# A change to a kernel

A Trainium2 kernel in raw Bass for eight cores. Each change is traced through the code before it is run; then its result is given, and at the end why.

## The inputs

From the reference program:

~~~python
D_MODEL = 1024
BATCH = 8
SEQ = 2048
DEPTH = 2
DEC_BATCH = 128
DEC_SEQ = 8
PAST_LEN = 16384
D_MIX = D_MODEL
D_A = D_MIX // 2
A_HEADS = 8
A_HEAD_DIM = D_A // A_HEADS
CHUNK = 128
D_B = D_MIX // 4
CONV_B = 31
D_C = D_MIX - D_A - D_B
CONV_C = 3
D_IN = 2 * D_A + 2 * D_B + 3 * D_C
D_FF = 4 * D_MODEL
EPS = 1e-6
def setup_inputs(seed: int = 0) -> dict:
    key = jax.random.key(seed)
    ks = jax.random.split(key, 24)
    nrm = lambda k, shp, sc: jax.random.normal(k, shp, jnp.float32) * sc
    return {
        "x_prompt": nrm(ks[0], (BATCH, SEQ, D_MODEL), 1.0),
        "x_sample": nrm(ks[1], (DEC_BATCH, DEC_SEQ, D_MODEL), 1.0),
        "state_conv_b": nrm(ks[2], (DEPTH, DEC_BATCH, CONV_B - 1, D_B), 0.5),
        "state_conv_c": nrm(ks[3], (DEPTH, DEC_BATCH, CONV_C - 1, D_C), 0.5),
        "norm1_g": 1.0 + nrm(ks[4], (DEPTH, D_MODEL), 0.02),
        "w_in": nrm(ks[5], (DEPTH, D_MODEL, D_IN), D_MODEL ** -0.5),
        "a_ln_g": 1.0 + nrm(ks[6], (DEPTH, D_A), 0.02),
        "a_ln_b": nrm(ks[7], (DEPTH, D_A), 0.02),
        "a_ws": nrm(ks[8], (DEPTH, A_HEADS, CHUNK, CHUNK), CHUNK ** -0.5),
        "a_bias": 1.0 + nrm(ks[9], (DEPTH, A_HEADS, CHUNK), 0.02),
        "b_conv_w": nrm(ks[10], (DEPTH, CONV_B, D_B), CONV_B ** -0.5),
        "b_conv_b": nrm(ks[11], (DEPTH, D_B), 0.02),
        "b_ln_g": 1.0 + nrm(ks[12], (DEPTH, D_B), 0.02),
        "b_ln_b": nrm(ks[13], (DEPTH, D_B), 0.02),
        "c_conv_w": nrm(ks[14], (DEPTH, CONV_C, D_C), CONV_C ** -0.5),
        "w_out": nrm(ks[15], (DEPTH, D_MIX, D_MODEL), D_MIX ** -0.5),
        "norm2_g": 1.0 + nrm(ks[16], (DEPTH, D_MODEL), 0.02),
        "w_ff1": nrm(ks[17], (DEPTH, D_MODEL, D_FF), D_MODEL ** -0.5),
        "w_ff2": nrm(ks[18], (DEPTH, D_FF, D_MODEL), D_FF ** -0.5),
        "norm_f_g": 1.0 + nrm(ks[19], (D_MODEL,), 0.02),
    }
~~~

## The kernel

This version passes the check below. Parts that the changes do not touch are left out, as marked.

~~~python
import numpy as np
from contextlib import ExitStack
import concourse.bass as bass
import concourse.mybir as mybir
from concourse.bass_utils import run_bass_kernel_spmd
F32 = mybir.dt.float32
BF16 = mybir.dt.bfloat16
AF = mybir.ActivationFunctionType
ALU = mybir.AluOpType
D = 1024
DA = 512
DB = 256
# ... lines 13 to 15 left out
L = 2
TP = 2048
TS = 128
T = TP + TS
# ... lines 20 to 22 left out
NM = 18
PIECES = [(0, 0, 2), (0, 2, 4), (0, 6, 6), (0, 12, 5), (1, 0, 6), (1, 6, 6), (1, 12, 5)]
NK = len(PIECES)
FLY = [p[0] for p in PIECES]
FT0 = [p[1] for p in PIECES]
NTF = [p[2] for p in PIECES]
NBLK = 4
# ... lines 30 to 34 left out
def ly(m):
    return m // 9
def isamp(m):
    return m % 9 == 8
def nt(m):
    return 1 if isamp(m) else 2
def TI(m):
    return 17 * (m // 9) + 2 * (m % 9)
def tile0(m):
    return 2 * (m % 9)
def halos(m):
    return m + 1 - m // 9
def qn1(m):
    return 0 if m == 0 else 2 * m - 1
def qn2(m):
    return 2 * m + 2 if m < NM - 1 else 2 * NM - 1
NSEQ = [nt(0)] + [n for m in range(NM) for n in ([nt(m + 1)] if m + 1 < NM else []) + [nt(m)]]
def NC(q):
    return sum(NSEQ[:q])
def groups1(k):
    n = NTF[k]
    return [(0, n)] if n <= 2 else [(0, (n + 1) // 2), ((n + 1) // 2, n // 2)]
# ... lines 57 to 77 left out
    return sum(1 for i in range(k + 1) if t < NTF[i])
# ... lines 79 to 92 left out
    return sum(NTF[i] for i in range(k) if FLY[i] == L - 1) + t
# ... lines 94 to 106 left out
        units = stage_units(k)
# ... lines 108 to 116 left out
def units_at(m, pos):
    return PLACE.get(m * len(POS) + POS.index(pos), [])
class Sems:
    pass
def build_nc():
    nc = bass.Bass("TRN2", target_bir_lowering=False)
    def din(name, shape):
        return nc.dram_tensor(name, list(shape), F32, kind="ExternalInput").ap()
    def dout(name, shape):
        return nc.dram_tensor(name, list(shape), F32, kind="ExternalOutput").ap()
# ... lines 127 to 135 left out
    b_conv_w = din("b_conv_w", [L, 31, DB])
    b_conv_b = din("b_conv_b", [L, DB])
    b_ln_g = din("b_ln_g", [L, DB])
    b_ln_b = din("b_ln_b", [L, DB])
    c_conv_w = din("c_conv_w", [L, 3, DC])
    w_out = din("w_out", [L, D, D])
    norm2_g = din("norm2_g", [L, D])
    w_ff1 = din("w_ff1", [L, D, DFF])
    w_ff2 = din("w_ff2", [L, DFF, D])
    norm_f_g = din("norm_f_g", [D])
    y_o = dout("y", [T, D])
    ncbp_o = dout("ncb_p", [L, 30, DB])
    nccp_o = dout("ncc_p", [L, 2, DC])
    ncbs_o = dout("ncb_s", [L, NQ * 30, DB])
    nccs_o = dout("ncc_s", [L, NQ * 2, DC])
# ... lines 151 to 157 stand in the diff
    with ExitStack() as es:
        def sb(name, shape, dt):
            return es.enter_context(nc.sbuf_tensor(name, list(shape), dt))
        def sem(name):
            return es.enter_context(nc.semaphore(name))
        Win = sb("Win", [128, 8, DIN], BF16)
        Wout = sb("Wout", [128, 8, D], BF16)
        W = [sb("W%d" % i, [128, 8, 512], BF16) for i in range(4)]
        XF = sb("XF", [128, 6, D], F32)
        h2T = sb("h2T", [128, 6, 8, 128], BF16)
        aT = sb("aT", [128, 8, 768], BF16)
        XM = [sb("XM%d" % i, [128, 2, D], F32) for i in range(2)]
# ... lines 170 to 176 stand in the diff
        CX = sb("CX", [128, 2, 258], F32)
        acc = sb("acc", [128, 2, 256], F32)
        tcp = sb("tcp", [128, 512], F32)
        th = sb("th", [128, 512], F32)
        wsT = sb("wsT", [128, 8, 128], BF16)
        BD = sb("BD", [128, 8, 128], BF16)
        BB = sb("BB", [128, 4, 128], F32)
        ident = sb("ident", [128, 128], F32)
        cA = sb("cA", [128, 128], F32)
        cB = sb("cB", [128, 36], F32)
        GS = sb("GS", [128, 2, NQ, 38], F32)
# ... lines 188 to 194 stand in the diff
        nst = sb("nst", [128, 2, 3, 2], F32)
        vst = sb("vst", [128, 2, 10], F32)
        yst = sb("yst", [128, 2, 10], F32)
        fst = sb("fst", [128, 2, 3], F32)
        ps = [es.enter_context(nc.psum_tensor("ps%d" % i, [128, 512], F32)) for i in range(8)]
        rl = [rlt[:, i * 384:(i + 1) * 384] for i in range(3)]
# ... lines 201 to 210 stand in the diff
        wsT1 = XF[:, 2, 0:512].bitcast(BF16).rearrange("p (h s) -> p h s", h=8)
        BD1 = XF[:, 2, 512:1024].bitcast(BF16).rearrange("p (h s) -> p h s", h=8)
# ... lines 213 to 241 left out
        S = Sems()
        S.cst = sem("cst")
        S.wm = [sem("wm0"), sem("wm1")]
        S.bias = [sem("bias0"), sem("bias1")]
        S.win = [sem("win%d" % i) for i in range(7)]
        S.wout = sem("wout")
        S.w = [sem("w%d" % i) for i in range(4)]
        S.xml = [sem("xml0"), sem("xml1")]
        S.lnl = sem("lnl")
        S.hst = sem("hst")
        S.gfl = sem("gfl")
        S.h2l = [sem("h2l0"), sem("h2l1")]
        S.gb = [sem("gb0"), sem("gb1")]
        S.xfl = [sem("xfl%d" % i) for i in range(6)]
        S.setl = sem("setl")
        S.xms = [sem("xms0"), sem("xms1")]
        S.hds = sem("hds")
        S.xfs = [sem("xfs%d" % i) for i in range(6)]
        S.spill = sem("spill")
        S.sto = sem("sto")
        S.stp = sem("stp")
        S.ovs = sem("ovs")
        S.consts = sem("consts")
        S.selm = sem("selm")
        S.tril = sem("tril")
        S.p_cst = sem("p_cst")
        S.d_cst = sem("d_cst")
        S.p_ws = sem("p_ws")
        S.a_ws = sem("a_ws")
        S.p_sel = sem("p_sel")
        S.a_sel = sem("a_sel")
        S.p_bd = sem("p_bd")
        S.d_bd = sem("d_bd")
        S.p_rs = sem("p_rs")
        S.d_bb = sem("d_bb")
        S.p_hl = sem("p_hl")
        S.a_hl = sem("a_hl")
        S.a_sq = sem("a_sq")
# ... lines 280 to 287 stand in the diff
        S.p_a = sem("p_a")
        S.p_v = sem("p_v")
        S.p_u = sem("p_u")
        S.p_b = sem("p_b")
        S.p_sp = sem("p_sp")
        S.a_tcp = sem("a_tcp")
        S.a_th = sem("a_th")
        S.a_gv = sem("a_gv")
        S.a_u = sem("a_u")
        S.d_cxh = sem("d_cxh")
        S.d_cx = sem("d_cx")
        S.d_gh = sem("d_gh")
        S.d_g = sem("d_g")
        S.d_cc = sem("d_cc")
        S.d_yc = sem("d_yc")
        S.d_vs = sem("d_vs")
        S.o_vr = sem("o_vr")
        S.d_vn = sem("d_vn")
        S.d_vo = sem("d_vo")
        S.d_mix = sem("d_mix")
        S.d_ya = sem("d_ya")
        S.d_tap = sem("d_tap")
        S.p_ct = sem("p_ct")
        S.d_ys = sem("d_ys")
        S.o_yr = sem("o_yr")
        S.d_yt = sem("d_yt")
        S.p_yb = sem("p_yb")
        S.a_yb = sem("a_yb")
        S.p_wo = sem("p_wo")
        S.d_wo = sem("d_wo")
        S.a_sc = sem("a_sc")
        S.p_st = sem("p_st")
        S.a_st = sem("a_st")
        S.p_sp8 = sem("p_sp8")
        S.a_sp8 = sem("a_sp8")
        S.p_f1 = sem("p_f1")
        S.a_rl = sem("a_rl")
        S.a_f = sem("a_f")
        S.p_f2 = sem("p_f2")
        S.d_x = sem("d_x")
        S.a_zs = sem("a_zs")
        S.o_ze = sem("o_ze")
        S.o_zr = sem("o_zr")
        S.d_y = sem("d_y")
        NHL = 5
        NSS = 5
# ... lines 334 to 338 left out
        def sync_engine(sp):
            def load_x(m):
                s = m % 2
                if m >= 2:
                    sp.wait_ge(S.xms[s], 16 * (m // 2))
                    sp.wait_ge(S.d_xn, NC(qn2(m - 2) + 1))
                if m == 10:
                    sp.wait_ge(S.d_vo, 3)
                t0, n = tile0(m), nt(m)
# ... lines 348 to 356 left out
                if isamp(m):
                    sp.dma_start(out=XM[s][:, 1, 0:512], in_=a_ln_g[ly(m):ly(m) + 1, :].partition_broadcast(128)).then_inc(S.lnl, 16)
                    sp.dma_start(out=XM[s][:, 1, 512:1024], in_=a_ln_b[ly(m):ly(m) + 1, :].partition_broadcast(128)).then_inc(S.lnl, 16)
            def load_hist(m):
# ... lines 361 to 363 left out
                l = ly(m)
# ... lines 365 to 370 left out
            def store_x(m):
                s, t0, n = m % 2, tile0(m), nt(m)
                sp.wait_ge(S.d_wo, 2 * TI(m + 1))
# ... lines 374 to 390 stand in the diff
            def load_xf(k):
                if k == 0:
# ... lines 393 to 395 left out
                for t in range(NTF[k]):
                    if k > 0 and slotuse(t, k - 1) > 0:
                        sp.wait_ge(S.xfs[t], 16 * slotuse(t, k - 1))
                    r = (FT0[k] + t) * 128
                    sp.dma_start(out=XF[:, t, :], in_=xm[FLY[k]][r:r + 128, :]).then_inc(S.xfl[t], 16)
            def store_tile(k, t):
                r = (FT0[k] + t) * 128
                if FLY[k] < L - 1:
# ... lines 404 to 408 left out
            def units(us):
                for (k, b, kind, i) in us:
                    if kind == 1 and b == NBLK - 1 and i == n1u(k) - 1 and k + 1 < NK and len(groups1(k + 1)) > 1:
                        load_h2(k + 1, 0)
                    if kind == 2 and b == NBLK - 1 and i >= NTF[k]:
                        store_tile(k, i - NTF[k])
                        if i == 2 * NTF[k] - 1 and k + 1 < NK:
                            load_xf(k + 1)
# ... lines 417 to 423 left out
            def reload():
                sp.wait_ge(S.spill, 16 * 3)
                sp.wait_ge(S.p_sp, 2 * 9)
                sp.wait_ge(S.d_ya, 2 * 9)
# ... lines 428 to 435 left out
            def store_states(l):
                n = NSS * l
                for s4 in range(4):
                    sp.wait_ge(S.a_st, n + s4 + 1)
                    sp.dma_start(out=ncbs_o[l, s4 * 120:(s4 + 1) * 120, :], in_=so[0:120, s4, :]).then_inc(S.sto, 16)
                sp.wait_ge(S.a_st, n + 5)
# ... lines 442 to 451 left out
            for l in range(L):
                sp.dma_start(out=Wm[l][:, :, :], in_=a_ws[l].rearrange("h t s -> t h s")).then_inc(S.wm[l], 16)
                for hh in range(8):
# ... lines 455 to 460 stand in the diff
            load_gb(0, 1)
            def second_norm(m):
                store_h(m)
                k = ending(m)
                if k is not None:
                    if k == 0 or len(groups1(k)) == 1:
                        load_h2(k, 0)
                    if len(groups1(k)) > 1:
                        load_h2(k, 1)
            for m in range(NM):
                load_hist(m)
                if m == 8:
                    sp.wait_ge(S.d_xn, NC(qn1(8) + 1))
                    load_gb(1, 0)
                if m == 10:
                    sp.wait_ge(S.d_xn, NC(qn2(8) + 1))
# ... lines 477 to 483 left out
                for pos in ("N2", "A5", "A6", "A7", "A8"):
                    units(units_at(m, pos))
# ... lines 486 to 492 stand in the diff
                    sp.dma_start(out=gfb[:], in_=norm_f_g.unsqueeze(0).partition_broadcast(128)).then_inc(S.gfl, 16)
                if m == 8:
                    reload()
                if isamp(m):
                    store_prompt_states(ly(m))
                for pos in ("K", "C1", "C2"):
                    units(units_at(m, pos))
# ... lines 500 to 502 left out
                if isamp(m):
                    store_states(ly(m))
                units(units_at(m, "D"))
# ... lines 506 to 512 left out
            sp.wait_ge(S.sto, 16 * NSS * L)
            sp.wait_ge(S.stp, 16 * 2 * L)
            sp.wait_ge(S.ovs, 16 * L)
        def tensor_engine(pe):
            def proj(m, b, j, off):
                n = 128 * nt(m)
                col = WCOL[j][0] + off
                ins = None
                for k in range(8):
                    ins = pe.matmul(ps[b][:, (off // 128) % 2 * n:((off // 128) % 2 + 1) * n], lhsT=Win[:, k, col:col + 128],
                                    rhs=hT[:, k, :n], start=(k == 0), stop=(k == 7))
# ... lines 524 to 530 stand in the diff
                proj(m, 5, 0, 128).then_inc(S.p_g, 1)
            def a2(m):
                pe.wait_ge(S.win[1], 32 * (ly(m) + 1))
                if m > 0:
                    pe.wait_ge(S.d_ya, 2 * m)
                proj(m, 6, 1, 0)
                proj(m, 6, 1, 128).then_inc(S.p_a, 1)
            def a3(m):
                pe.wait_ge(S.win[2], 32 * (ly(m) + 1))
                if m > 0:
                    pe.wait_ge(S.d_wo, 2 * TI(m))
                proj(m, 4, 2, 0)
                proj(m, 4, 2, 128).then_inc(S.p_c, 1)
            def a4(m):
                pe.wait_ge(S.win[3], 32 * (ly(m) + 1))
# ... lines 546 to 548 left out
            def av(m, tt):
                if tt == 0:
                    pe.wait_ge(S.win[4], 32 * (ly(m) + 1))
# ... lines 552 to 554 left out
                for k in range(8):
                    ins = pe.matmul(ps[4 + tt][:], lhsT=hT[:, k, tt * 128:(tt + 1) * 128], rhs=Win[:, k, 512:1024], start=(k == 0),
                                    stop=(k == 7))
                ins.then_inc(S.p_v, 1)
# ... lines 559 to 568 stand in the diff
                pe.wait_ge(S.win[6], 32 * (ly(m) + 1))
                pe.wait_ge(S.a_gv, TI(m) + 1)
                proj(m, 4, 6, 0)
                proj(m, 4, 6, 128).then_inc(S.p_b, 1)
            def spatial(m):
                pe.wait_ge(S.d_vn, TI(m + 1))
# ... lines 575 to 580 left out
                R = BD if isamp(m) else wsT
                for i in range(2):
                    if i == 0:
                        pe.wait_ge(S.a_gv, TI(m + 1))
                        pe.wait_ge(S.d_cx, m + 1)
                    else:
                        pe.wait_ge(S.a_u, 2 * m + 1)
                    for blk in (2 * i, 2 * i + 1):
                        for tt in range(nt(m)):
                            o = (blk % 2) * 256 + tt * 128
                            for h2 in range(2):
                                h = 2 * blk + h2
# ... lines 593 to 632 stand in the diff
                ins.then_inc(S.p_sp8, 1)
                pe.wait_ge(S.a_sp8, 2 * l + 1)
                for c in range(2):
                    ins = pe.transpose(ps[4][0:2, c * 128:(c + 1) * 128], CX[:, c, 256:258], ident[:])
# ... lines 637 to 646 stand in the diff
                    ins.then_inc(S.p_ct, 1)
# ... lines 648 to 653 stand in the diff
                    pe.wait_ge(S.a_sp8, 2 * (ly(m) + 1))
                for c in range(2):
                    for tt in range(nt(m)):
                        ins = pe.transpose(ps[4][:, c * n + tt * 128:c * n + (tt + 1) * 128], yt[:, tt, c * 128:(c + 1) * 128], ident[:])
                    ins.then_inc(S.p_yb, 1)
            def wo(m):
                pe.wait_ge(S.wout, 64 * (ly(m) + 1))
                pe.wait_ge(S.d_yc, m + 1)
                pe.wait_ge(S.d_ya, 2 * (m + 1))
                pe.wait_ge(S.a_yb, 2 * (m + 1))
                for tt in range(nt(m)):
                    for half in range(2):
                        if tt == 0 and half == 1 and m + 1 < NM:
                            pe.wait_ge(S.a_th, m + 2)
                        if tt == 1 and half == 0 and m + 1 < NM:
                            pe.wait_ge(S.d_g, m + 2)
# ... lines 670 to 673 left out
            def states(m):
                n = NSS * ly(m)
                pe.wait_ge(S.a_sc, 4 * (ly(m) + 1))
                pe.wait_ge(S.d_yt, TI(m + 1))
                if m + 1 < NM:
                    pe.wait_ge(S.d_g, m + 2)
                for s4 in range(4):
                    if s4 >= 2:
                        pe.wait_ge(S.a_st, n + s4 - 1)
                    for c in range(2):
                        ins = pe.transpose(ps[6 + s4 % 2][0:120, c * 128:(c + 1) * 128], [tcp, th][c][:, s4 * 120:(s4 + 1) * 120], ident[:])
                    ins.then_inc(S.p_st, 1)
                pe.wait_ge(S.a_st, n + 3)
                for c in range(2):
                    ins = pe.transpose(ps[6][0:32, c * 128:(c + 1) * 128], [tcp, th][c][:, 480:512], ident[:])
                ins.then_inc(S.p_st, 1)
            def setup(l):
# ... lines 691 to 695 left out
                for hg in range(2):
                    for j in range(4):
                        ins = pe.transpose(ps[2 + hg][:, j * 128:(j + 1) * 128], Wm[l][:, hg * 4 + j, :], ident[:])
# ... lines 699 to 705 stand in the diff
                                        stop=True)
                    ins.then_inc(S.p_sel, 1)
# ... lines 708 to 719 left out
            def f1(k, b, i):
                u = b1(k) + b * n1u(k) + i
                uh, j, hc = unit1(k, b, i)
                t0, n_t = groups1(k)[j]
# ... lines 724 to 730 stand in the diff
                    pe.wait_ge(S.a_sel, 4)
                    pe.wait_ge(S.d_bb, 8)
                n = 128 * n_t
                for c in range(8):
                    ins = pe.matmul(ps[u % 2][:, 0:n], lhsT=W[uh][:, c, hc % 4 * 128:(hc % 4 + 1) * 128], rhs=h2T[:, t0:t0 + n_t, c, :],
# ... lines 736 to 751 left out
            def units(us):
                for (k, b, kind, i) in us:
                    if kind == 1:
# ... lines 755 to 766 stand in the diff
                if m == 0:
                    setup(0)
                a3(m)
                units(units_at(m, "A3"))
                a4(m)
# ... lines 772 to 779 stand in the diff
                if nt(m) == 2:
                    av(m, 1)
# ... lines 782 to 785 left out
                units(units_at(m, "A8"))
                a9(m)
# ... lines 788 to 795 stand in the diff
                units(units_at(m, "A1"))
                if m + 1 < NM:
                    a2(m + 1)
                units(units_at(m, "A2"))
                hist(m)
                if isamp(m):
# ... lines 802 to 808 left out
                if isamp(m):
                    states(m)
# ... lines 811 to 823 stand in the diff
                ins.then_inc(S.a_sq, 1)
# ... lines 825 to 849 stand in the diff
                if m > 0:
                    act.wait_ge(S.d_yc, m)
                act.activation(out=th[:, :n], in_=ps[5][:, :n], func=AF.Tanh, scale=0.5).then_inc(S.a_th, 1)
            def a3(m):
                n = 256 * nt(m)
# ... lines 855 to 858 left out
                if m == 9:
                    act.wait_ge(S.p_st, NSS)
                act.activation(out=tcp[:, :n], in_=ps[4][:, :n], func=AF.Copy).then_inc(S.a_tcp, 1)
            def av(m, tt):
                act.wait_ge(S.p_v, TI(m) + tt + 1)
                if m > 0:
                    act.wait_ge(S.d_vn, TI(m))
                if m == 9:
                    act.wait_ge(S.ovs, 16)
                act.activation(out=gv[:, tt, :], in_=ps[4 + tt][:], func=AF.Gelu_apprx_tanh).then_inc(S.a_gv, 1)
            def au(m, j):
# ... lines 870 to 876 stand in the diff
                i = hl_of(m)
                if i is None:
                    return
                act.wait_ge(S.p_hl, hl_count(m) + 1)
                for c in range(2):
                    if i < 4:
                        act.activation(out=GS[:, c, i * 4:(i + 1) * 4, 0:30],
                                       in_=ps[4][:, c * 128:c * 128 + 120].rearrange("p (q t) -> p q t", q=4), func=AF.Copy,
                                       scale=2.0).then_inc(S.a_hl, 1)
                    else:
                        act.activation(out=CXS[:, c, :, 0:2], in_=q3(ps[4][:, c * 128:c * 128 + 32]), func=AF.Copy).then_inc(S.a_hl, 1)
            def c2(m):
                n = 128 * nt(m)
                if m > 0:
                    act.wait_ge(S.p_wo, 2 * TI(m))
                if m == 9:
                    act.wait_ge(S.sto, 16 * NSS)
                act.wait_ge(S.p_yb, 2 * m + 2)
                for c in range(2):
                    act.activation(out=cat[:, 4 + c, :n], in_=ps[4][:, c * n:(c + 1) * n], func=AF.Silu, scale=blg(ly(m), c),
# ... lines 897 to 903 stand in the diff
                act.activation(out=xnf[0:2, 256:512], in_=ps[4][0:2, 0:256], func=AF.Copy).then_inc(S.a_sp8, 1)
            def states(m):
                n = NSS * ly(m)
                act.wait_ge(S.p_yb, 2 * (m + 1))
                act.wait_ge(S.d_g, min(m + 2, NM))
                act.wait_ge(S.d_cx, m + 1)
                act.wait_ge(S.p_wo, 2 * TI(m + 1))
                for c in range(2):
                    act.activation(out=q3([tcp, th][c][:, 0:480]), in_=GS[:, c, :, 8:38], func=AF.Copy).then_inc(S.a_sc, 1)
                    act.activation(out=q3([tcp, th][c][:, 480:512]), in_=CXS[:, c, :, 8:10], func=AF.Copy).then_inc(S.a_sc, 1)
                for s4 in range(4):
                    act.wait_ge(S.p_st, n + s4 + 1)
                    act.activation(out=so[0:120, s4, :], in_=ps[6 + s4 % 2][0:120, 0:256], func=AF.Copy, scale=0.5
                                   ).then_inc(S.a_st, 1)
                act.wait_ge(S.p_st, n + 5)
                act.activation(out=hst[0:32, :], in_=ps[6][0:32, 0:256], func=AF.Copy).then_inc(S.a_st, 1)
            def setup(l):
                for hg in range(2):
                    act.wait_ge(S.p_ws, 2 * l + hg + 1)
                    act.activation(out=WSL[l][:, hg * 4:(hg + 1) * 4, :], in_=ps[2 + hg][:].rearrange("p (c t) -> p c t", c=4),
                                   func=AF.Copy).then_inc(S.a_ws, 1)
                for hg in range(2):
# ... lines 926 to 928 left out
                    act.activation(out=tmx[hg], in_=ps[hg][0:8, :], func=AF.Copy).then_inc(S.a_sel, 1)
# ... lines 930 to 942 left out
            def square(k, b, i):
                u = b1(k) + b * n1u(k) + i
                uh, j, hc = unit1(k, b, i)
                t0, n_t = groups1(k)[j]
                if uh == 0 and hc == 0 and k + b > 0:
                    pk, pb = (k, b - 1) if b > 0 else (k - 1, NBLK - 1)
                    act.wait_ge(S.p_f2, b2(pk) + (pb * 2 + 1) * NTF[pk] + min(t0 + n_t, NTF[pk]))
                act.wait_ge(S.a_rl, u + 1)
                act.activation(out=aT[:, hc, t0 * 128:(t0 + n_t) * 128], in_=rl[u % 3][:, :128 * n_t], func=AF.Square).then_inc(S.a_f, 1)
# ... lines 952 to 961 left out
            def units(us):
                for (k, b, kind, i) in us:
                    if kind == 1:
                        f1(k, b, i)
# ... lines 966 to 972 stand in the diff
                    setup(0)
                a3(m)
                units(units_at(m, "A3"))
# ... lines 976 to 983 stand in the diff
                if nt(m) == 2:
                    av(m, 1)
# ... lines 986 to 990 left out
                    n1s(m + 1)
# ... lines 992 to 999 stand in the diff
                units(units_at(m, "A1"))
                units(units_at(m, "A2"))
                hist(m)
                if isamp(m):
# ... lines 1004 to 1008 left out
                if isamp(m):
                    states(m)
                units(units_at(m, "D"))
# ... lines 1012 to 1018 stand in the diff
            taps = [0]
            def tap(m):
                l = ly(m)
                n = 128 * nt(m)
                i = taps[0] - 62 * m
                k, c = i // 2, i % 2
                if isamp(m):
# ... lines 1026 to 1028 left out
                if i == 0:
                    dve.wait_ge(S.d_g, m + 1)
                    if isamp(m):
# ... lines 1032 to 1034 left out
                    if m > 0:
                        dve.wait_ge(S.p_ct, TI(m))
# ... lines 1037 to 1046 left out
            def norm_x(m, q, i):
                dve.wait_ge(S.o_rs, q + 1)
                dve.wait_ge(S.gb[i], 16 * (ly(m) + 1))
                for tt in range(nt(m)):
                    dve.scalar_tensor_tensor(out=xn[:, tt, :], in0=XM[m % 2][:, tt, :], scalar=nst[:, q % 2, 2, tt:tt + 1], in1=gb[i][:],
                                             op0=ALU.mult, op1=ALU.mult).then_inc(S.d_xn, 1)
# ... lines 1053 to 1074 left out
            def glu(m):
# ... lines 1076 to 1080 left out
                else:
                    dve.wait_ge(S.d_g, m)
# ... lines 1083 to 1095 left out
                ins.then_inc(S.d_g, 1)
# ... lines 1097 to 1104 left out
            def convc(m):
# ... lines 1106 to 1112 left out
                dve.wait_ge(S.d_g, m + 1)
                if m == 9:
                    dve.wait_ge(S.p_st, NSS)
                for k in range(3):
                    for c in range(2):
                        i = 6 * m + 2 * k + c
                        if isamp(m):
# ... lines 1120 to 1128 left out
            def vnorm(m):
                for tt in range(nt(m)):
                    v = TI(m) + tt
# ... lines 1132 to 1138 stand in the diff
                    l = ly(m)
                    x = XM[m % 2][:, 1, :]
# ... lines 1141 to 1147 left out
            def yc(m):
                n = 128 * nt(m)
                dve.wait_ge(S.p_b, m + 1)
                dve.wait_ge(S.d_cc, 6 * (m + 1))
                if m > 0:
                    dve.wait_ge(S.p_wo, 2 * TI(m))
                if m == 9:
                    dve.wait_ge(S.sto, 16 * NSS)
                dve.tensor_tensor(out=cat[:, 6:8, :n], in0=ps[4][:, 0:2 * n].rearrange("p (c t) -> p c t", c=2), in1=accC[:, :, :n],
                                  op=ALU.mult).then_inc(S.d_yc, 1)
            def ya(m):
                l = ly(m)
                n = 128 * nt(m)
                dve.wait_ge(S.a_u, 2 * (m + 1))
# ... lines 1162 to 1165 left out
                for i in range(2):
                    p = ps[5 + i]
                    dve.wait_ge(S.p_sp, 2 * m + i + 1)
# ... lines 1169 to 1179 left out
                    dve.tensor_tensor(out=cat[:, 2 * i:2 * i + 2, :n], in0=p[:].rearrange("p (c t) -> p c t", c=2)[:, :, :n],
                                      in1=uT[:, 2 * i:2 * i + 2, :n], op=ALU.mult).then_inc(S.d_ya, 1)
            def ystat(m):
                dve.wait_ge(S.p_ct, TI(m + 1))
                for tt in range(nt(m)):
                    dve.bn_stats(out=yst[:, tt, 0:6], in_=ps[7][:, tt * 256:(tt + 1) * 256]).then_inc(S.d_ys, 1)
                for tt in range(nt(m)):
                    dve.wait_ge(S.d_ys, 2 * TI(m) + m + tt + 1)
                    dve.bn_aggr(out=yst[:, tt, 6:8], in_=yst[:, tt, 0:6]).then_inc(S.d_ys, 1)
                n = nt(m)
                dve.wait_ge(S.d_ys, 2 * TI(m + 1) + m)
                dve.tensor_scalar(out=yst[:, 0:n, 8], in0=yst[:, 0:n, 7], scalar1=EPS, scalar2=None, op0=ALU.add).then_inc(S.d_ys, 1)
            def ynorm(m):
                dve.wait_ge(S.o_yr, m + 1)
                dve.wait_ge(S.d_cx, m + 1)
                for tt in range(nt(m)):
                    dve.tensor_scalar(out=yt[:, tt, :], in0=ps[7][:, tt * 256:(tt + 1) * 256], scalar1=yst[:, tt, 6:7],
                                      scalar2=yst[:, tt, 9:10], op0=ALU.subtract, op1=ALU.mult).then_inc(S.d_yt, 1)
            def wo(m):
                for tt in range(nt(m)):
                    for half in range(2):
# ... lines 1201 to 1203 left out
                        dve.tensor_tensor(out=x, in0=ps[4 + 2 * tt + half][:], in1=x, op=ALU.add).then_inc(S.d_wo, 1)
# ... lines 1205 to 1230 left out
            def units(us, m, fill=4):
                for (k, b, kind, i) in us:
                    if kind == 2:
                        f2(k, b, i)
                        if FLY[k] == L - 1 and b == NBLK - 1:
                            if i > NTF[k]:
                                final(k, i - NTF[k] - 1)
                            if i == 2 * NTF[k] - 1:
                                final(k, NTF[k] - 1)
                    if m is not None:
                        some_taps(m, 3 if kind == 1 else 1)
                if m is not None and not us:
                    some_taps(m, fill)
# ... lines 1244 to 1298 left out
        def gpsimd_engine(pool):
# ... lines 1300 to 1328 left out
            def vpow(m):
                n = nt(m)
                pool.wait_ge(S.d_vs, 3 * TI(m + 1))
                pool.tensor_tensor(out=vst[:, 0:n, 9], in0=vst[:, 0:n, 8], in1=mhalf[:, 0:n], op=ALU.pow).then_inc(S.o_vr, 1)
            def ypow(m):
                n = nt(m)
                pool.wait_ge(S.d_ys, 2 * TI(m + 1) + m + 1)
# ... lines 1336 to 1345 left out
            def units(us):
                for (k, b, kind, i) in us:
                    B = k * NBLK + b
                    if kind == 1 and last_use(k, b, i):
                        pool.wait_ge(S.p_f1, b1(k) + b * n1u(k) + i + 1)
                        load_w(B + 1, unit1(k, b, i)[0])
                    if kind == 2 and i % NTF[k] == NTF[k] - 1:
                        pool.wait_ge(S.p_f2, b2(k) + b * 2 * NTF[k] + i + 1)
                        load_w(B + 1, 2 + i // NTF[k])
                    if kind == 2 and FLY[k] == L - 1 and b == NBLK - 1 and i >= NTF[k]:
                        final(k, i - NTF[k])
# ... lines 1357 to 1361 left out
            pool.memset(ident[:], 0.0).then_inc(S.consts, 1)
            pool.memset(mhalf[:], -0.5).then_inc(S.consts, 1)
            pool.wait_ge(S.consts, 2)
# ... lines 1365 to 1381 stand in the diff
            load_wout(0)
            tril(1)
            for m in range(NM):
                for pos in ("A3", "A4", "N2", "A5", "A6"):
                    units(units_at(m, pos))
# ... lines 1387 to 1389 left out
                if m + 1 < NM:
                    norm(qn1(m + 1), nt(m + 1))
# ... lines 1392 to 1394 left out
                units(units_at(m, "A9"))
                if m == 8:
                    pool.wait_ge(S.p_b, m + 1)
# ... lines 1398 to 1407 left out
                if m == 8:
                    pool.wait_ge(S.p_wo, 2 * TI(m + 1))
# ... lines 1410 to 1455 left out
~~~

## The check

Each version is built for the chip and then run in the instruction-level simulator with its race detector on. The run must end, and the outputs must be finite and agree with the reference within bounds. A version can fail by a data race, a semaphore race, a deadlock, NaN or inf, wrong values, a read of memory that it has not written, or a refusal by the build. The simulator fills memory that was never written with NaN and refuses most reads of bytes that still belong to an earlier tile.

## Change 1, to the kernel above

~~~diff
--- before.py
+++ after.py
@@ -151,7 +151,7 @@
     vs_o = dout("v_s", [L, TS, DA])
     xm = [nc.dram_tensor("xm%d" % i, [T, D], F32).ap() for i in range(L)]
     xf = nc.dram_tensor("xf", [T, D], F32).ap()
-    hd = [nc.dram_tensor("hd%d" % i, [17, 128, D], BF16).ap() for i in range(L)]
+    hd = [nc.dram_tensor("hd%d" % i, [T, D], BF16).ap() for i in range(L)]
     wsd = nc.dram_tensor("wsd", [128, 1024], BF16).ap()
     bdd = nc.dram_tensor("bdd", [128, 1024], BF16).ap()
     bbd = nc.dram_tensor("bbd", [128, 512], F32).ap()
@@ -170,7 +170,8 @@
         xn = sb("xn", [128, 2, D], BF16)
         gb = [sb("gb%d" % i, [128, D], F32) for i in range(2)]
         hT = sb("hT", [128, 8, 256], BF16)
-        uv = sb("uv", [128, 2, D], BF16)
+        uT = sb("uT", [128, 4, 256], BF16)
+        vn = sb("vn", [128, 2, DA], BF16)
         cat = sb("cat", [128, 8, 256], BF16)
         gv = sb("gv", [128, 2, DA], F32)
         G = sb("G", [128, 2, 286], F32)
@@ -188,7 +189,6 @@
         CXS = sb("CXS", [128, 2, NQ, 10], F32)
         gfb = sb("gfb", [128, D], F32)
         rlt = sb("rlt", [128, 3 * 384], BF16)
-        ident_bf = sb("ident_bf", [128, 128], BF16)
         hst = sb("hst", [128, 256], F32)
         ones_bf = sb("ones_bf", [128, 64], BF16)
         mhalf = sb("mhalf", [128, 2], F32)
@@ -201,10 +201,6 @@
         junk = rlt[:, 0:D]
         accC = th[:].rearrange("p (c t) -> p c t", c=2)
         xnf = xn[:].rearrange("p t d -> p (t d)").bitcast(F32)
-        psb = [p[:].bitcast(BF16) for p in ps]
-        uT = uv[:, 0, :].rearrange("p (c t) -> p c t", c=4)
-        vn = uv[:, 1, :].rearrange("p (t c) -> p t c", t=2)
-        h2s = uv[:].rearrange("p t (c n) -> p t c n", c=8)
         yt = tcp[:].rearrange("p (t c) -> p t c", t=2)
         so = cat[:].rearrange("p a b -> p (a b)").bitcast(F32).rearrange("p (s c) -> p s c", s=4)
         Wm = [XF[:, i, :].rearrange("p (h s) -> p h s", h=8) for i in range(2)]
@@ -280,8 +276,7 @@
         S.o_ne = sem("o_ne")
         S.o_rs = sem("o_rs")
         S.d_xn = sem("d_xn")
-        S.p_nt = sem("p_nt")
-        S.a_nv = sem("a_nv")
+        S.htl = sem("htl")
         S.p_c = sem("p_c")
         S.p_g = sem("p_g")
         S.p_x = sem("p_x")
@@ -374,17 +369,24 @@
                 sp.dma_start(out=xm[ly(m)][t0 * 128:(t0 + n) * 128, :].rearrange("(t p) d -> p t d", p=128), in_=XM[s][:, 0:n, :]
                              ).then_inc(S.xms[s], 16)
             def store_h(m):
-                t0, n = tile0(m), nt(m)
-                sp.wait_ge(S.a_nv, NC(qn2(m) + 1))
-                sp.dma_start(out=hd[ly(m)][t0:t0 + n].rearrange("t p f -> p t f"),
-                             in_=h2s[:, 0:n, :, :].rearrange("p t c n -> p t (c n)")).then_inc(S.hds, 16)
+                t0, n, q = tile0(m), nt(m), qn2(m)
+                sp.wait_ge(S.d_xn, NC(q + 1))
+                sp.dma_start(out=hd[ly(m)][t0 * 128:(t0 + n) * 128, :].rearrange("(t p) d -> p t d", p=128), in_=xn[:, 0:n, :]
+                             ).then_inc(S.hds, 16)
             def load_h2(k, j):
                 t0, n = groups1(k)[j]
                 if k > 0:
                     sp.wait_ge(S.p_f1, b1(k))
                 sp.wait_ge(S.hds, 16 * (group_of(FLY[k], FT0[k] + t0 + n - 1) + 1))
-                sp.dma_start(out=h2T[:, t0:t0 + n, :, :].rearrange("p t c n -> p t (c n)"),
-                             in_=hd[FLY[k]][FT0[k] + t0:FT0[k] + t0 + n].rearrange("t p f -> p t f")).then_inc(S.h2l[j], 16)
+                for t in range(t0, t0 + n):
+                    r = (FT0[k] + t) * 128
+                    sp.dma_start_transpose(out=h2T[:, t, :, :], in_=hd[FLY[k]][r:r + 128, :]).then_inc(S.h2l[j], 16)
+            def transpose_n1(m):
+                if m > 0:
+                    sp.wait_ge(S.p_b, m)
+                for tt in range(nt(m)):
+                    sp.wait_ge(S.d_xn, NC(qn1(m)) + tt + 1)
+                    sp.dma_start_transpose(out=hT[:, :, tt * 128:(tt + 1) * 128], in_=xn[:, tt, :]).then_inc(S.htl, 16)
             def load_gb(l, i):
                 src = [norm1_g, norm2_g][i]
                 sp.dma_start(out=gb[i][:], in_=src[l:l + 1, :].partition_broadcast(128)).then_inc(S.gb[i], 16)
@@ -455,6 +457,7 @@
                     blk, h2 = hh // 2, hh % 2
                     sp.dma_start(out=BBL[l][h2 * 64:(h2 + 1) * 64, blk, :],
                                  in_=a_bias[l, hh:hh + 1, :].partition_broadcast(64)).then_inc(S.bias[l], 16)
+            transpose_n1(0)
             sp.wait_ge(S.win[3], 32)
             load_x(1)
             sp.wait_ge(S.win[6], 32)
@@ -486,7 +489,10 @@
                 if isamp(m):
                     sp.wait_ge(S.d_vo, 3 * (ly(m) + 1))
                     sp.dma_start(out=vs_o[ly(m), :, :], in_=gv[:, 1, :]).then_inc(S.ovs, 16)
-                for pos in ("A9", "B", "N1", "A1", "A2"):
+                units(units_at(m, "A9"))
+                if m + 1 < NM:
+                    transpose_n1(m + 1)
+                for pos in ("B", "N1", "A1", "A2"):
                     units(units_at(m, pos))
                 if m == 0:
                     spill()
@@ -524,7 +530,7 @@
                 return ins
             def a1(m):
                 pe.wait_ge(S.win[0], 32 * (ly(m) + 1))
-                pe.wait_ge(S.a_nv, NC(qn1(m) + 1))
+                pe.wait_ge(S.htl, 16 * TI(m + 1))
                 if m > 0:
                     pe.wait_ge(S.d_ya, 2 * m - 1)
                 proj(m, 5, 0, 0)
@@ -559,10 +565,12 @@
             def au(m, j):
                 if j == 0:
                     pe.wait_ge(S.win[5], 32 * (ly(m) + 1))
+                    pe.wait_ge(S.d_g, m + 1)
                 if m > 0:
-                    pe.wait_ge(S.a_nv, NC(qn2(m - 1) + 1))
-                else:
-                    pe.wait_ge(S.d_g, 1)
+                    pe.wait_ge(S.d_wo, 2 * TI(m))
+                    pe.wait_ge(S.d_yt, TI(m))
+                    if isamp(m - 1):
+                        pe.wait_ge(S.a_st, NSS * (ly(m - 1) + 1))
                 proj(m, 6 + j, 5, j * 256)
                 proj(m, 6 + j, 5, j * 256 + 128).then_inc(S.p_u, 1)
             def a9(m):
@@ -593,40 +601,19 @@
                                 ins = pe.matmul(ps[5 + i][h2 * 64:(h2 + 1) * 64, o:o + 128],
                                                 lhsT=vn[:, tt, h * 64:(h + 1) * 64], rhs=R[:, h, :], start=True, stop=True)
                     ins.then_inc(S.p_sp, 1)
-            def norm_t(q, banks):
-                for tt in range(NSEQ[q]):
-                    pe.wait_ge(S.d_xn, NC(q) + tt + 1)
-                    for c in range(8):
-                        ins = pe.transpose(psb[banks[tt]][:, c * 128:(c + 1) * 128], xn[:, tt, c * 128:(c + 1) * 128], ident_bf[:])
-                    ins.then_inc(S.p_nt, 1)
-            def n1(m):
-                if m > 0:
-                    pe.wait_ge(S.a_u, 2 * m)
-                    pe.wait_ge(S.d_yc, m)
-                norm_t(qn1(m), NB1)
-            def n2(m):
-                pe.wait_ge(S.d_wo, 2 * TI(m + 1))
-                pe.wait_ge(S.d_yt, TI(m + 1))
-                if m + 1 < NM:
-                    pe.wait_ge(S.d_g, m + 2)
-                if isamp(m):
-                    pe.wait_ge(S.a_st, NSS * (ly(m) + 1))
-                norm_t(qn2(m), NB2)
             def hist(m):
                 i = hl_of(m)
                 if i is None:
                     return
                 n = hl_count(m)
                 pe.wait_ge(S.hst, 16 * (n + 1))
-                pe.wait_ge(S.a_nv, NC(qn1(m + 1) + 1))
+                pe.wait_ge(S.d_yc, m + 1)
                 r = 120 if i < 4 else 32
                 for c in range(2):
                     ins = pe.transpose(ps[4][:, c * 128:c * 128 + r], hst[0:r, c * 128:(c + 1) * 128], ident[0:r, 0:r])
                 ins.then_inc(S.p_hl, 1)
             def prompt_states(m):
                 l = ly(m)
-                if m + 1 < NM:
-                    pe.wait_ge(S.a_nv, NC(qn1(m + 1) + 1))
                 pe.wait_ge(S.d_yc, m + 1)
                 for c in range(2):
                     ins = pe.transpose(ps[4][0:30, c * 128:(c + 1) * 128], G[:, c, 256:286], ident[:])
@@ -637,10 +624,7 @@
                 ins.then_inc(S.p_sp8, 1)
             def c1(m):
                 pe.wait_ge(S.d_tap, 62 * (m + 1))
-                if m + 1 < NM:
-                    pe.wait_ge(S.a_nv, NC(qn1(m + 1) + 1))
-                else:
-                    pe.wait_ge(S.a_u, 2 * NM)
+                pe.wait_ge(S.a_u, 2 * (m + 1))
                 for tt in range(nt(m)):
                     for c in range(2):
                         ins = pe.transpose(ps[7][:, tt * 256 + c * 128:tt * 256 + (c + 1) * 128], acc[:, c, tt * 128:(tt + 1) * 128], ident[:])
@@ -648,6 +632,7 @@
             def c2(m):
                 n = 128 * nt(m)
                 pe.wait_ge(S.d_yt, TI(m + 1))
+                pe.wait_ge(S.d_yc, m + 1)
                 if hl_of(m) is not None:
                     pe.wait_ge(S.a_hl, 2 * (hl_count(m) + 1))
                 if isamp(m):
@@ -699,7 +684,7 @@
                     ins.then_inc(S.p_ws, 1)
                 pe.wait_ge(S.selm, 1)
                 pe.wait_ge(S.d_cst, 3)
-                pe.wait_ge(S.consts, 6)
+                pe.wait_ge(S.consts, 5)
                 for hg in range(2):
                     for j in range(4):
                         ins = pe.matmul(ps[hg][0:8, j * 128:(j + 1) * 128], lhsT=Wm[l][0:8, hg * 4 + j, 0:8], rhs=Sel, start=True,
@@ -724,7 +709,7 @@
                 if first_use(k, b, i):
                     pe.wait_ge(S.w[uh], 32 * (k * NBLK + b + 1))
                 if b == 0 and uh == 0 and hc == 0:
-                    pe.wait_ge(S.h2l[j], 16 * sum(1 for x in range(k + 1) if len(groups1(x)) > j))
+                    pe.wait_ge(S.h2l[j], 16 * sum(groups1(x)[j][1] for x in range(k + 1) if len(groups1(x)) > j))
                 if u >= 2:
                     pe.wait_ge(S.a_rl, u - 1)
                 else:
@@ -755,12 +740,10 @@
                         f1(k, b, i)
                     else:
                         f2(k, b, i)
-            NB1, NB2 = [7, 4], [6, 7]
-            pe.wait_ge(S.consts, 4)
+            pe.wait_ge(S.consts, 3)
             pe.wait_ge(S.cst, 16 * 7)
             pe.transpose(ps[0][:, 0:128], cstA, ident[:]).then_inc(S.p_cst, 1)
             pe.transpose(ps[1][:, 0:NCST], cstB[0:NCST, :], ident[0:NCST, 0:NCST]).then_inc(S.p_cst, 1)
-            n1(0)
             a1(0)
             a2(0)
             for m in range(NM):
@@ -772,8 +755,6 @@
                 if m == 0:
                     setup(1)
                 units(units_at(m, "A4"))
-                if m > 0:
-                    n2(m - 1)
                 units(units_at(m, "N2"))
                 av(m, 0)
                 units(units_at(m, "A5"))
@@ -788,8 +769,6 @@
                 units(units_at(m, "A9"))
                 spatial(m)
                 units(units_at(m, "B"))
-                if m + 1 < NM:
-                    n1(m + 1)
                 units(units_at(m, "N1"))
                 if m + 1 < NM:
                     a1(m + 1)
@@ -811,13 +790,19 @@
                 units(units_at(m, "D"))
             units(units_at(NM, "A3"))
             units(units_at(NM, "A4"))
-            n2(NM - 1)
             units(units_at(NM, "N2"))
             units(stage_units(NK - 1))
         def scalar_engine(act):
             def norm_sq(m, q):
-                if q > 0:
-                    act.wait_ge(S.p_nt, NC(q))
+                if q == qn1(m):
+                    if m >= 2:
+                        act.wait_ge(S.hds, 16 * (m - 1))
+                    elif m == 1:
+                        act.wait_ge(S.htl, 16 * TI(1))
+                elif m + 1 < NM:
+                    act.wait_ge(S.htl, 16 * TI(m + 2))
+                else:
+                    act.wait_ge(S.hds, 16 * m)
                 for tt in range(nt(m)):
                     ins = act.activation(out=xn[:, tt, :], in_=XM[m % 2][:, tt, :], func=AF.Square, scale=1.0 / 32.0,
                                          accum_out=nst[:, q % 2, 0, tt:tt + 1])
@@ -825,25 +810,11 @@
             def n1s(m):
                 act.wait_ge(S.xml[m % 2], 16 * (m // 2 + 1))
                 norm_sq(m, qn1(m))
-            def n1v(m):
-                if m > 0:
-                    act.wait_ge(S.p_b, m)
-                for tt in range(nt(m)):
-                    act.wait_ge(S.p_nt, NC(qn1(m)) + tt + 1)
-                    act.activation(out=hT[:, :, tt * 128:(tt + 1) * 128], in_=psb[[7, 4][tt]].rearrange("p (c n) -> p c n", c=8),
-                                   func=AF.Copy).then_inc(S.a_nv, 1)
             def n2s(m):
                 act.wait_ge(S.d_wo, 2 * TI(m + 1))
                 if isamp(m):
                     act.wait_ge(S.stp, 32 * (ly(m) + 1))
                 norm_sq(m, qn2(m))
-            def n2v(m):
-                act.wait_ge(S.p_sp, 2 * (m + 1))
-                act.wait_ge(S.d_ya, 2 * (m + 1))
-                for tt in range(nt(m)):
-                    act.wait_ge(S.p_nt, NC(qn2(m)) + tt + 1)
-                    act.activation(out=h2s[:, tt, :, :], in_=psb[6 + tt].rearrange("p (c n) -> p c n", c=8), func=AF.Copy
-                                   ).then_inc(S.a_nv, 1)
             def a2(m):
                 n = 256 * nt(m)
                 act.wait_ge(S.p_g, m + 1)
@@ -870,7 +841,7 @@
                 n = 128 * nt(m)
                 act.wait_ge(S.p_u, 2 * m + j + 1)
                 if m > 0:
-                    act.wait_ge(S.hds, 16 * m)
+                    act.wait_ge(S.d_ya, 2 * m)
                 act.activation(out=uT[:, 2 * j:2 * j + 2, :n], in_=ps[6 + j][:, 0:2 * n].rearrange("p (c t) -> p c t", c=2),
                                func=AF.Gelu_apprx_tanh).then_inc(S.a_u, 1)
             def hist(m):
@@ -897,7 +868,7 @@
                                    bias=blb(ly(m), c)).then_inc(S.a_yb, 1)
             def prompt_states(m):
                 l = ly(m)
-                act.wait_ge(S.p_nt, NC(qn1(min(m + 1, NM - 1)) + 1))
+                act.wait_ge(S.htl, 16 * TI(min(m + 2, NM)))
                 act.wait_ge(S.p_sp8, 2 * l + 1)
                 act.activation(out=xnf[0:30, 0:256], in_=ps[4][0:30, 0:256], func=AF.Copy, scale=0.5).then_inc(S.a_sp8, 1)
                 act.wait_ge(S.p_sp8, 2 * l + 2)
@@ -966,7 +937,6 @@
                     elif FLY[k] == L - 1 and b == NBLK - 1 and i >= NTF[k]:
                         final_sq(k, i - NTF[k])
             n1s(0)
-            n1v(0)
             a2(0)
             for m in range(NM):
                 if m == 0:
@@ -976,8 +946,6 @@
                 if m == 0:
                     setup(1)
                 units(units_at(m, "A4"))
-                if m > 0:
-                    n2v(m - 1)
                 units(units_at(m, "N2"))
                 av(m, 0)
                 units(units_at(m, "A5"))
@@ -992,8 +960,6 @@
                 units(units_at(m, "A8"))
                 units(units_at(m, "A9"))
                 units(units_at(m, "B"))
-                if m + 1 < NM:
-                    n1v(m + 1)
                 units(units_at(m, "N1"))
                 if m + 1 < NM:
                     a2(m + 1)
@@ -1012,7 +978,6 @@
                 n2s(m)
             units(units_at(NM, "A3"))
             units(units_at(NM, "A4"))
-            n2v(NM - 1)
             units(units_at(NM, "N2"))
             units(stage_units(NK - 1))
         def vector_engine(dve):
@@ -1132,7 +1097,7 @@
                     if tt == 0:
                         dve.wait_ge(S.o_vr, m + 1)
                         if m > 0:
-                            dve.wait_ge(S.hds, 16 * m)
+                            dve.wait_ge(S.p_sp, 2 * m)
                     dve.tensor_scalar(out=vn[:, tt, :], in0=gv[:, tt, :], scalar1=vst[:, tt, 6:7], scalar2=vst[:, tt, 9:10],
                                       op0=ALU.subtract, op1=ALU.mult).then_inc(S.d_vn, 1)
                 if isamp(m):
@@ -1365,17 +1330,15 @@
             pool.affine_select(out=ident[:], in_=ident[:], pattern=[[-1, 128]], compare_op=ALU.not_equal, fill=1.0, base=0,
                                channel_multiplier=1).then_inc(S.consts, 1)
             norm(qn1(0), 2)
-            pool.wait_ge(S.consts, 3)
-            pool.tensor_copy(out=ident_bf[:], in_=ident[:]).then_inc(S.consts, 1)
             load_win(0, (2, 3, 4, 5, 6))
             pool.memset(ones_bf[:], 1.0).then_inc(S.consts, 1)
             pool.memset(Msk, 1.0).then_inc(S.consts, 1)
-            pool.wait_ge(S.consts, 6)
+            pool.wait_ge(S.consts, 5)
             for t in range(NQ):
                 pool.tensor_copy(out=Sel[:, t * 8:(t + 1) * 8], in_=ident[0:8, 0:8])
             pool.affine_select(out=q3(Msk), in_=q3(Msk), pattern=[[-8, NQ], [0, 8]], compare_op=ALU.is_ge, fill=0.0, base=0,
                                channel_multiplier=1).then_inc(S.consts, 1)
-            pool.wait_ge(S.consts, 7)
+            pool.wait_ge(S.consts, 6)
             pool.affine_select(out=q3(Msk), in_=q3(Msk), pattern=[[8, NQ], [0, 8]], compare_op=ALU.is_ge, fill=0.0, base=7,
                                channel_multiplier=-1).then_inc(S.selm, 1)
             tril(0)
~~~

### Trace

1. Hunks in order.
   - `hd` becomes row-major `[T, D]` BF16.
   - `uv` splits into `uT` and `vn`; `ident_bf`, `psb` and `h2s` go.
   - `S.p_nt`, `S.a_nv` go; `S.htl` arrives.
   - `store_h` stores `xn` itself; `load_h2` issues one DMA transpose per tile on `S.h2l[j]`; `transpose_n1` fills `hT`.
   - SP calls it before the loop and after the "A9" units.
   - PE waits change in `a1`, `au`, `hist`, `prompt_states`, `c1`, `c2`, `f1`; `norm_t`, `n1`, `n2` go (banks 4, 6, 7).
   - ACT: `norm_sq` gets waits on `hds`/`htl`; `n1v`, `n2v` go; `au` waits on `d_ya`; `prompt_states` waits on `htl`.
   - DVE `vnorm` waits on `p_sp`; Pool `consts` is renumbered.

2. Sizes and views. `uv` took 2·1024·2 = 4096 bytes; `uT` takes 4·256·2 = 2048 and `vn` 2·512·2 = 2048. `ident_bf` frees 256. Space does not grow. `uT` is written by `au` and read by `ya`; `vn` is written by `vnorm` and read by `spatial`, under the same names.

3. DMA transposes. Both forms move BF16, from `xn[:, tt, :]` (128 by 1024) or 128 rows of `hd`, into an SBUF `[128, 8, 128]`. The Trainium skill's DMA page asks for 2-byte data, an SBUF destination, a partition count divisible by 16 and an HWDGE issuer; SP satisfies all of these. It also warns of corruption between two transposing streams; every transpose here is issued from SP, so there is one stream.

4. `htl` counts. m=0 adds 32 and `a1(0)` waits 16·TI(1) = 32. m=8 (one tile) ends at TI(9)·16 = 17·16 = 272. m=17 ends at 34·16 = 544. Can a partial count pass? Each wait names the total of everything issued so far, and `transpose_n1(m)` waits `p_b >= m`, which PE raises after `a1(m-1)` has consumed its own total. Closed.

5. `hT` reuse: `a9` is PE's last projection from `hT`, and `sp.wait_ge(S.p_b, m)` stands before each overwrite. PE matmuls finish in program order, so earlier readers are done too.

6. `h2l` counts. `groups1` gives (0,2) for n=2, (0,2),(2,2) for 4, (0,3),(3,3) for 6, (0,3),(3,2) for 5. `f1` sums `groups1(x)[j][1]`, the tile counts: j=0 gives 2, 4, 7 after pieces 0, 1, 2. `load_h2` adds 16 per tile. They match, and `p_f1 >= b1(k)` holds back the next piece.

7. `consts`: memset 1, memset 2, `affine_select` 3, `ones_bf` 4, `Msk` 5, second select 6. PE's waits of 3 and 5 and Pool's of 5 and 6 match. Further users of `consts` in omitted lines cannot be checked.

8. SP blocking. `transpose_n1(0)` needs `d_xn` 1 and 2, hence x tile 0 and `gb[0]`; those loads are in omitted lines. In iteration m, `transpose_n1(m+1)` needs the norm of `qn1(m+1)`, whose square waits `hds >= 16*m`; that store, `store_h(m-1)`, precedes `n1`'s use of `xn`. `n2s(m)` then waits for `htl` 16·TI(m+2), already issued by SP. No cycle shows.

9. PSUM. `hist` on bank 4 now waits `d_yc >= m+1`, after DVE read `a9`'s result. `c1` on bank 7 waits `a_u >= 2*(m+1)`, after ACT read `au`'s bank 7. `c2` gains `d_yc`. `au` on banks 6 and 7 waits `d_wo`, `d_yt` and, after a sample block, `a_st`, covering `wo`, `ynorm` and `states`. These close.

10. `uT` and `vn` reuse: `au` waits `d_ya >= 2*m` (previous `ya` finished), `vnorm` waits `p_sp >= 2*m` (previous `spatial` finished). Both close locally, but both replaced `hds >= 16*m`. Did other accesses rest on that?

11. `xn` under `norm_sq`. The q order is n1(0), n1(1), n2(0), n1(2), n2(1), ..., n1(17)=33, n2(16)=34, n2(17)=35. For q=1, `htl` 32 covers q=0. For q=3 (m=2), `hds` 16 covers `store_h(0)`. For q=2 (m=0), `htl` 16·TI(2) covers n1(1). For q=35, `hds >= 16*17` covers `store_h(16)`. All squares are ordered.

12. `xn` has another writer: `xnf` is its F32 view, and ACT `prompt_states` writes `xnf[0:30, 0:256]` and `xnf[0:2, 256:512]`. For m=8 the wait is `htl` 16·TI(10) = 16·19 = 304, the transposes of n1(9), q=17, the latest contents of `xn`. q=17's own square waited for `hds` 128. Closed.

13. For m=17 the wait is 16·TI(min(19,18)) = 16·34 = 544, the transposes of n1(17), q=33. But the latest contents are q=34, n2(16), squared by `n2s(16)` at the end of iteration 16. Their reader is `store_h(16)`, a DMA from `xn[:, 0:2, :]`. Is its completion, `hds` 272, awaited before ACT writes?

14. Candidates. ACT's own `hds` 16·17 is in `n2s(17)`, after `prompt_states(17)`; `n1s(18)` does not exist. `au(17)` formerly waited for `hds` 272 and now waits for `d_ya`; DVE's `vnorm(17)` lost the same wait. The other wait, `p_sp8 >= 3`, comes from PE `prompt_states(17)`, which waits `d_yc >= 18`: the mixer chain, without `hds`. Formerly PE itself transposed `xn` in `n2(16)`, ahead of `p_sp8`; that too is gone.

15. Could FF work carry it? `load_h2(6, 0)` covers tiles 12 to 14, so it waits for `hds` 272 on SP, but piece 6 ends with m=17 and the printed lines run `stage_units(NK - 1)` after the loop. SP waiting there does not hold ACT. `store_prompt_states` follows ACT's write instead. No printed edge joins the DMA's read to the write.

16. The bytes overlap: `xnf[0:30, 0:256]` is the first 1024 bytes of partitions 0 to 29, columns 0 to 511 of `xn[:, 0, :]`, which `store_h(16)` reads. DMA and ACT are independent, so only a semaphore could order them. In time the store probably finishes early, so values may be right, but a race detector works on order.

17. Forecast: the transposes, counts, banks and spaces trace cleanly. The unordered pair is ACT's `prompt_states(17)` write to `xnf` against SP's `store_h(16)` read of `xn`. It is present on every schedule, so a data race is expected, barring a hidden `hds` wait.

Verdict before the run: it fails with a data race (chance of passing: 10 in 100).

### Result

The version failed with a data race.

~~~text
RaceCondition: Single-core race (core 0)
WRITE(xn) without proper synchronization with prior op READ(xn) that updates hds to 272, but this WRITE only waited on hds >= 256. The prior op is SDMA packets on HWDGE queue of SP (qSPDynamicHW) engines 0,1,2,3,4,5,6,7,8,9,10,11,12,13,14,15 (#224 on engine 0).
Prior Instruction I-19306 :  SP DMACopy out=[dt.bfloat16@hd1_set+1835008:[[1024, 128], [131072, 2], [1, 1024]]] in=[dt.bfloat16@xn_set:[[2048, 128], [1024, 2], [1, 1024]]] queue=qSPDynamicHW mode=Copy oob_is_err=True cce_op=AluOpType.bypass single_packet=False ant_dge_precooked=True  update:S[hds]+=16
Current Instruction I-13084 : ACT Activation out=[dt.float32@xn_set:[[1024, 30], [1, 256]]] in=[dt.float32@ps4_set:[[512, 30], [1, 256]], 0, 0.5, 0] func=ActivationFunctionType.Copy  update:S[a_sp8]++1
~~~

## Trying a fix

Steps 13 to 16 found this fault: the message's READ is `store_h(16)`, raising `hds` to 272, its WRITE ACT's `xnf[0:30, 0:256]`, having waited only for 256. `prompt_states` must wait `hds >= 16*m`: 272 at m=17, 128 at m=8. This also covers its second write.

~~~diff
--- before.py
+++ after.py
@@ -870,4 +870,5 @@
                 l = ly(m)
                 act.wait_ge(S.htl, 16 * TI(min(m + 2, NM)))
+                act.wait_ge(S.hds, 16 * m)
                 act.wait_ge(S.p_sp8, 2 * l + 1)
                 act.activation(out=xnf[0:30, 0:256], in_=ps[4][0:30, 0:256], func=AF.Copy, scale=0.5).then_inc(S.a_sp8, 1)
~~~

At m=17 the new wait orders both `xnf` writes after `store_h(16)`. That store needs `n2s(16)`, which ACT passed earlier, so no cycle appears provided SP issues it at its likely place near "N2". The next store depends on `n2s(17)`, so its increment follows the wait. At m=8 the count 128 was already awaited. No space is added. The remaining risk is an access in left-out lines that rested on the removed PE or ACT waits. Chance of passing: 77 in 100.

The patched version passed the check.

The pass confirms that the reported pair is ordered and that the likely place of `store_h(16)` near "N2", which was a guess at left-out lines, causes no deadlock; the patched version was not run on a chip. The patch cures the fault. ACT can no longer copy states while `store_h(16)` is in flight; at m=8 the wait adds nothing. A wait for `hds` in ACT's `au` would also do, but would hold every block.

## Why change 1 failed

The rule, from the message and the Trainium skill's DMA page: only the full completion count shows a DMA done, so, where no later DMA of the same queue has been waited for, a compute engine's write over the bytes that an SP DMA reads must be ordered after that count, by its own wait or through another engine that waited for it. In the kernel before, `store_h` read `h2s` and the readers of `xn` were PE transposes, which PE had issued ahead of the transposes that raise `p_sp8`. A chip has no other order there either: a late store would put state values into `hd`, though in time it probably finishes first (not run).

The trace in hindsight. The forecast was right, by the true cause. Steps 13 and 14 decided it. Step 9 says "`c1` on bank 7 waits `a_u >= 2*(m+1)`, after ACT read `au`'s bank 7"; that is sound. Step 8 is too general at both ends of the loop: the square of m+1 waits for `hds` `16 * ((m+1) - 1)` = 16·m only for m ≥ 1, and at m=0 it waits for `htl` 32. Its "`n2s(m)` then waits for `htl` 16·TI(m+2)" also fails at m=17, where `norm_sq` waits for `hds` 272 instead, as step 11 has it. Step 12's "`hds` 128" recounts: n1(9) waits 16·8 = 128. Steps 7, 8 and 15 rested partly on left-out lines; the patched version's pass settles the doubts about `consts` and deadlock in the simulator.

To carry over. When a buffer's reader moves from an engine to a DMA, list every writer of that buffer through all its views, and check at the last trip, where a `min` clamps the index, that each is ordered after the latest DMA's full count, by a wait of its own or through a chain of waits.
